# A change to a kernel

A Trainium2 kernel in raw Bass. Each change is traced through the code before it is run; then its result is given, and at the end why.

## The inputs

From the reference program:

~~~python
D_MODEL = 1024
BATCH = 1
SEQ = 512
DEPTH = 1
CHUNK = 64
N_MEM = 256
EPS = 1e-6
A_HEADS = 16
A_KV_HEADS = 2
A_HEAD_DIM = 64
A_GROUP = A_HEADS // A_KV_HEADS
WINDOW = 128
WIN_CHUNKS = WINDOW // CHUNK
KEY_SPAN = WIN_CHUNKS * CHUNK
REL_BUCKETS = 32
REL_MAX_DIST = WINDOW
X_HEADS = 4
X_HEAD_DIM = 128
POOL_WINDOWS = (2, 4, 8, 16)
POOL_GROUPS = len(POOL_WINDOWS)
POOL_GROUP_DIM = 128
POOL_WIDTH = POOL_GROUPS * POOL_GROUP_DIM
N_BRANCH = 3
D_FF = -(-8 * D_MODEL // 768) * 256
A_Q = A_HEADS * A_HEAD_DIM
A_KV = A_KV_HEADS * A_HEAD_DIM
X_Q = X_HEADS * X_HEAD_DIM
IN_COLS = A_Q + 2 * A_KV + X_Q + POOL_WIDTH + N_BRANCH * D_MODEL
kernel_name = "hybrid_swa_sink_pool_memxattn_block"
_drawn_inputs = setup_inputs
def setup_inputs(seed: int = 0) -> dict:
    key = jax.random.key(seed)
    ks = jax.random.split(key, 24)
    f32 = jnp.float32
    def nrm(k, shape, fan_in):
        return jax.random.normal(k, shape, f32) * (fan_in ** -0.5)
    def gain(k, shape):
        return jnp.ones(shape, f32) + 0.02 * jax.random.normal(k, shape, f32)
    L = DEPTH
    return {
        "x": jax.random.normal(ks[0], (BATCH, SEQ, D_MODEL), f32),
        "mem": jax.random.normal(ks[1], (BATCH, N_MEM, D_MODEL), f32),
        "norm_mix_pre": gain(ks[2], (L, D_MODEL)),
        "norm_mix_post": gain(ks[3], (L, D_MODEL)),
        "norm_mem": gain(ks[4], (L, D_MODEL)),
        "w_in": nrm(ks[5], (L, D_MODEL, IN_COLS), D_MODEL),
        "rel_bias": 0.1 * jax.random.normal(ks[6], (REL_BUCKETS, A_HEADS), f32),
        "attn_sinks": 0.5 * jax.random.normal(ks[7], (L, A_HEADS), f32),
        "w_mem_kv": nrm(ks[8], (L, D_MODEL, 2 * X_Q), D_MODEL),
        "w_pool_map": nrm(ks[9], (L, POOL_GROUPS, POOL_GROUP_DIM, POOL_GROUP_DIM), POOL_GROUP_DIM),
        "pool_scale": gain(ks[10], (L, POOL_WIDTH)),
        "w_branch_a": nrm(ks[11], (L, A_Q, D_MODEL), A_Q),
        "w_branch_x": nrm(ks[12], (L, X_Q, D_MODEL), X_Q),
        "w_branch_p": nrm(ks[13], (L, POOL_WIDTH, D_MODEL), POOL_WIDTH),
        "w_out": nrm(ks[14], (L, D_MODEL, D_MODEL), D_MODEL),
        "norm_ffn_pre": gain(ks[15], (L, D_MODEL)),
        "norm_ffn_post": gain(ks[16], (L, D_MODEL)),
        "w_ffn_gate": nrm(ks[17], (L, D_MODEL, D_FF), D_MODEL),
        "w_ffn_up": nrm(ks[18], (L, D_MODEL, D_FF), D_MODEL),
        "w_ffn_down": nrm(ks[19], (L, D_FF, D_MODEL), D_FF),
    }
def setup_inputs(seed=0):
    import zlib
    import numpy as np
    out = dict(_drawn_inputs(seed))
    spreads = {}
    factors = {'norm_mix_pre': 3.073,
     'norm_mix_post': 3.653,
     'norm_mem': 8.0,
     'rel_bias': 14.997,
     'attn_sinks': 64.0,
     'pool_scale': 9.841,
     'norm_ffn_pre': 3.447,
     'norm_ffn_post': 51.976}
    for name, (base, spread) in spreads.items():
        noise = np.random.default_rng([zlib.crc32(name.encode()), seed]).standard_normal(out[name].shape)
        drawn = base * np.exp(spread * noise) if base else spread * noise
        out[name] = __import__('jax').numpy.asarray(drawn.astype(out[name].dtype))
    for name, factor in factors.items():
        out[name] = (out[name] * factor).astype(out[name].dtype)
    return out
~~~

## The kernel

This version passes the check below. Parts that the changes do not touch are left out, as marked.

~~~python
import math
from contextlib import ExitStack
import numpy as np
import concourse.bass as bass
from concourse import mybir
F32 = mybir.dt.float32
F32R = mybir.dt.float32r
BF16 = mybir.dt.bfloat16
ALU = mybir.AluOpType
ACT = mybir.ActivationFunctionType
AX_X = mybir.AxisListType.X
P = 128
SEQ, D, N_MEM = 512, 1024, 256
TT, MT, KT = SEQ // P, N_MEM // P, D // P
CHUNK = 64
NC_ = SEQ // CHUNK
A_HEADS, HD, GROUPS = 16, 64, 2
KEYS = 2 * CHUNK
X_HEADS = 4
POOL_WINDOWS = (2, 4, 8, 16)
PAD = 16
# ... lines 22 to 31 left out
GATE_COL = PIN_COL + 4 * P
A_UNITS = GROUPS * NC_ // 2
# ... lines 34 to 37 left out
BLOCK_K = 4
# ... lines 39 to 41 left out
OPS = 7
# ... lines 43 to 48 left out
X_SCALE = 10
# ... lines 50 to 56 stand in the diff
    exact = nb // 2
# ... lines 58 to 61 left out
def products():
    return [("P1", "A11", "B11", "A"), ("P2", "A12", "B21", "B"), ("P6", "S2", "T2", "A"), ("P5", "S1", "T1", "C"),
            ("P7", "S3", "T3", "A"), ("P4", "A22", "T4", "D"), ("P3", "S4", "B22", "C")]
# ... lines 65 to 67 left out
def plan():
    steps = [[("mem", k)] for k in range(KT)]
# ... lines 70 to 72 left out
    steps += [[("pin", g)] for g in range(4)]
    def halves(kind, j):
# ... lines 75 to 90 stand in the diff
def encoder_block(nc, x, x_t, mem_t, g_mix_pre, g_mix_post, g_mem, w_in, rel_bias, sinks, w_mem_kv, w_pool_map,
                  pool_scale, w_branch_a, w_branch_x, w_branch_p, w_out, g_ffn_pre, g_ffn_post,
                  w_gate, w_up, w_down, out):
    steps, stream = plan()
    NS = len(steps)
    tiles = [t for s in steps for t in s]
    tile_no = {t: n for n, t in enumerate(tiles)}
# ... lines 98 to 104 stand in the diff
        if t[0] != "mem":
            d = copied_no if t[0] in copied_kinds else merged_no
            d[t] = len(d) + 1
    def ap(t, offset, pattern):
        return bass.AP(t.tensor, t.offset + offset, pattern)
# ... lines 110 to 112 left out
    def sb(name, kb, shape, dt=F32):
        return nc.alloc_sbuf_tensor_at(name, shape, dt, offset=BASE + int(kb * KB))
# ... lines 115 to 120 left out
    gates = sb("gates", 72, [P, 12, SEQ])
# ... lines 122 to 129 left out
    mrg_hi, mrg_lo = sb("mrg_hi", 96, [P, KT, SEQ], F32R), sb("mrg_lo", 112, [P, KT, SEQ], F32R)
    oa_hi, oa_lo = sb("oa_hi", 128, [P, 8, SEQ], F32R), sb("oa_lo", 144, [P, 8, SEQ], F32R)
# ... lines 132 to 139 left out
    ox_hi, ox_lo = sb("ox_hi", 160, [P, 4, SEQ], F32R), sb("ox_lo", 168, [P, 4, SEQ], F32R)
    op_hi, op_lo = sb("op_hi", 176, [P, 4, SEQ], F32R), sb("op_lo", 184, [P, 4, SEQ], F32R)
# ... lines 142 to 147 left out
    part = sb("part", 200, [P, SEQ])
    late_gates = sb("late_gates", 160, [P, 8, SEQ])
    late_op = [[sb(f"late_op{i}_{m}", narrow_at[(A0 + i) % 3] + 4 * n, [P, 4, 2 * P], F32R)[:, :, :]
# ... lines 151 to 153 left out
    late_kept = {"U1": sb("late_U1", 204, [P, 2, 2 * P]), "U2": sb("late_U2", 200, [P, 2, 2 * P])}
    late_kept["U3"] = late_kept["U1"]
# ... lines 156 to 164 stand in the diff
    for i, b in enumerate(("B11", "B21", "B12", "B22")):
        h2[b] = [sb(f"{b}_{part}", 148 + 8 * i + 4 * m, [P, 4, 2 * P], F32R) for m, part in enumerate(("hi", "lo"))]
    for i, b in enumerate(("T1", "T2", "T3", "T4")):
        h2[b] = [sb(f"{b}_{part}", 40 + 8 * i + 4 * m, [P, 4, 2 * P], F32R) for m, part in enumerate(("hi", "lo"))]
# ... lines 169 to 171 left out
    plain = {b: sb(f"{b}_f32", 112 + 4 * i, [P, 4, 2 * P]) for i, b in enumerate(("B11", "B21", "B12", "B22"))}
    plain |= {b: sb(f"{b}_f32", 96 + 4 * i, [P, 4, 2 * P]) for i, b in enumerate(("T1", "T2", "T3", "T4"))}
    sums = [sb("sum_odd", 180, [P, 4, 2 * P]), sb("sum_even", 184, [P, 4, 2 * P])]
    op_at = [72, 76, 80, 16, 20, 24, 28]
    op_slot = [[sb(f"op{i}_{part}", a, [P, 4, 2 * P], F32R) for a, part in zip(at, ("hi", "lo"))]
               for i, at in enumerate(((72, 76), (80, 192), (16, 20), (24, 28)))]
    up_out, gate_out = sb("up_out", 32, [P, 2, SEQ]), sb("gate_out", 36, [P, 2, SEQ])
    kept = {u: sb(u, 196 + 2 * n, [P, 2, 2 * P]) for n, u in enumerate(("U1", "U2", "U3"))}
    y_post = [sb(f"y_post{i}", 32 + 4 * i, [P, D]) for i in range(2)]
    w_block = {b: sb(b, a, [P, BLOCK_K, 512]) for b, a in (("W11", 148), ("W21", 156), ("W22", 172), ("W12", 180))}
    s_sum = {b: sb(b, a, [P, BLOCK_K, 2 * P]) for b, a in (("S1", 188), ("S2", 164), ("S4", 168))}
# ... lines 183 to 216 left out
    denom = small("denom", [P, 8])
# ... lines 218 to 223 stand in the diff
    with ExitStack() as ctx:
# ... lines 225 to 232 left out
        for n, t in enumerate(tiles):
# ... lines 234 to 236 left out
            step = next(i for i, end in enumerate(step_end) if n < end)
# ... lines 238 to 245 stand in the diff
        def mem_bank(m, h):
            return bk(2 * m + h)
        def sem(name):
            return ctx.enter_context(nc.semaphore(name))
# ... lines 250 to 253 left out
        row_in = [sem(f"row_in{k}") for k in range(KT)]
# ... lines 255 to 261 stand in the diff
        consts_ready, pads_ready, warmed = sem("consts_ready"), sem("pads_ready"), sem("warmed")
# ... lines 263 to 270 left out
        tile_full, tile_copied, tile_merged = sem("tile_full"), sem("tile_copied"), sem("tile_merged")
        masked = sem("masked")
        scores_full, scores_read, neg_max_ready, exps_done = (sem(n) for n in ("scores_full", "scores_read", "neg_max_ready", "exps_done"))
# ... lines 274 to 280 stand in the diff
        plain_ready, t_hi_done, t_split = sem("plain_ready"), sem("t_hi_done"), sem("t_split")
        block_in = {b: sem(f"{b}_in") for b in ("A11", "A12", "A21", "A22")}
        sums_ready = sem("sums_ready")
        late_in = {b: sem(f"late_{b}_in") for b in ("A11", "A12", "A21", "A22")}
        late_sums, late_hi, late_split, late_done = (sem(n) for n in ("late_sums", "late_hi", "late_split", "late_done"))
# ... lines 286 to 291 stand in the diff
        s_made, t_made, blocks_hi, blocks_split, rows_done = (sem(n) for n in ("s_made", "t_made", "blocks_hi", "blocks_split", "rows_done"))
# ... lines 293 to 297 left out
        wa_v = w_branch_a.rearrange("(k p) n -> p k n", p=P)
        wp_v, wx_v = (w.rearrange("(k p) n -> p k n", p=P) for w in (w_branch_p, w_branch_x))
        def chunk_halves(first):
# ... lines 301 to 304 left out
            if kind == "ffn":
                v, col = (up_v, gate_v)[n // 2], 0
            else:
                t, i = steps[n][0]
                if t in "px":
                    v = wp_v if t == "p" else wx_v
# ... lines 311 to 319 stand in the diff
            return [v[:, 4 * h:4 * h + 4, col:col + 2 * P] for h in range(2)]
# ... lines 321 to 338 left out
        def wait_split_free(eng, s):
            kind, n = stream[s]
            if kind == "step" and A0 <= n < A0 + 3:
# ... lines 342 to 354 stand in the diff
                i = n - K0
                if i == 0:
                    eng.wait_ge(blocks_out, 4 * PAIRS)
                elif i == 3:
                    eng.wait_ge(down_used, 1)
# ... lines 360 to 380 left out
        def split_hi(eng, s):
            if s < KT:
                eng.wait_ge(row_in[s], 16)
            elif s % 2 == 0:
                eng.wait_ge(raw_in[s // 2 % 2], raw_count(s // 2))
            wait_split_free(eng, s)
            hi, src = split_at(s)[0], raw_view(s)
            if s < HALVED:
                eng.activation(hi[:, 0:4, :], src[:, 0:4, :], ACT.Copy).then_inc(half_hi[s], 1)
                eng.activation(hi[:, 4:8, :], src[:, 4:8, :], ACT.Copy).then_inc(weights_hi, 1)
            else:
                eng.activation(hi, src, ACT.Copy).then_inc(weights_hi, 1)
        def split_lo(eng, s):
            hi, lo = split_at(s)
            if s < HALVED:
                eng.wait_ge(half_hi[s], 1)
                eng.tensor_tensor(lo[:, 0:4, :], raw_view(s)[:, 0:4, :], hi[:, 0:4, :].bitcast(F32), ALU.subtract)\
                   .then_inc(half_split[s], 1)
                eng.wait_ge(weights_hi, s + 1)
                eng.tensor_tensor(lo[:, 4:8, :], raw_view(s)[:, 4:8, :], hi[:, 4:8, :].bitcast(F32), ALU.subtract)\
                   .then_inc(weights_split, 1)
                return
            eng.wait_ge(weights_hi, s + 1)
            eng.tensor_tensor(lo, raw_view(s), hi.bitcast(F32), ALU.subtract).then_inc(weights_split, 1)
# ... lines 405 to 428 left out
        ROW_MOVES, SCALE_BANK = 38, 6
# ... lines 430 to 448 left out
        def mix_slot(j):
            return gates[:, j if j < 4 else 4 + j, :]
# ... lines 451 to 466 left out
        def late_token(name, hi):
            if name[0] == "T":
# ... lines 469 to 474 stand in the diff
            return f[:, bass.ds(2 * j, 2), :]
        def h2_at(t, h, hi):
# ... lines 477 to 479 left out
        def _(sp):
# ... lines 481 to 488 left out
            def load_chunk(c):
                sp.wait_ge(weights_split, 2 if c == 4 else 2 * c - 2)
                for h in range(2):
                    load_half(c, h, raw_in[c % 2])
# ... lines 493 to 550 left out
            for g in range(len(LATE)):
# ... lines 552 to 559 left out
                else:
                    sp.wait_ge(late_split, late_number(g - 1, 4))
                load_late("A21", g)
                if g > 0:
                    sp.wait_ge(late_split, late_number(g - 1, 5))
                load_late("A22", g)
# ... lines 566 to 576 stand in the diff
                load_chunk(c)
# ... lines 578 to 630 left out
        def _(pool):
# ... lines 632 to 644 left out
            def link(ins):
                chain[0] += 1
                ins.then_inc(pool_chain, 1)
                pool.wait_ge(pool_chain, chain[0])
# ... lines 649 to 668 left out
            pool.wait_ge(rows_turned, E_V - KT)
# ... lines 670 to 675 stand in the diff
                if g == 0:
                    pool.wait_ge(neg_max_ready, (steps.index([("pin", 0)]) - UNIT0) // 2 + 2)
                if g >= 1:
                    pool.wait_ge(tile_full, tile_no[("map", g - 1)] + 1)
# ... lines 680 to 684 left out
                diff = pooled[2 + n % 2]
# ... lines 686 to 691 stand in the diff
                link(pool.tensor_tensor(late_t[dst][0][:, :, :], late_token(name, True).bitcast(F32),
                                        late_token(name, False).bitcast(F32), ALU.add))
# ... lines 694 to 700 left out
            token_diff("T2", "T2", "T1")
# ... lines 702 to 707 stand in the diff
            pool.wait_ge(rows_turned, E_V - KT + 2 * TT)
# ... lines 709 to 724 left out
        def _(act):
# ... lines 726 to 762 left out
            def take(t):
                kind, i = t
                n = tile_no[t]
                src = bk(bank_of[n])
                act.wait_ge(tile_full, n + 1)
                if kind == "map":
                    act.activation(op_hi[:, i, :], src, ACT.Copy, scale=scale_p[:, i:i + 1]).then_inc(map_hi_done, 1)
            def sigmoids(i):
# ... lines 771 to 779 stand in the diff
                    act.wait_ge(late_in[name], 16 * g + 16)
# ... lines 781 to 786 left out
                    act.wait_ge(tile_full, tile_no[("gate", EARLY_GATES - 1)] + 1)
# ... lines 788 to 851 left out
            done = 2
            for s in range(NS):
                if unit_at(s - 2, 0) is not None:
                    o_hi(unit_at(s - 2, 0))
                if s == A0:
# ... lines 857 to 864 stand in the diff
                if s == KT:
# ... lines 866 to 901 left out
                if s == A0 - 3:
                    token_hi("T3")
# ... lines 904 to 911 stand in the diff
                    act.activation(h2_at(t, h, True), as4(row_bank(t, h)), ACT.Copy)\
                        .then_inc(turned_hi, 1)
            def plain_copy(t, signal=plain_ready):
                act.wait_ge(out_full, TT)
# ... lines 916 to 1095 left out
        def _(dve):
            chain = [0]
            def link(ins):
                chain[0] += 1
                ins.then_inc(vec_chain, 1)
                dve.wait_ge(vec_chain, chain[0])
# ... lines 1102 to 1200 left out
            def map_lo(g):
                dve.wait_ge(map_hi_done, g + 1)
                dve.scalar_tensor_tensor(out=op_lo[:, g, :], in0=bk(bank_of[tile_no[("map", g)]]), scalar=scale_p[:, g:g + 1],
                                         in1=op_hi[:, g, :].bitcast(F32), op0=ALU.mult, op1=ALU.subtract)\
                   .then_inc(tile_merged, 1)
            def merge(t):
# ... lines 1207 to 1231 stand in the diff
                dve.tensor_tensor(lo, late_block(products()[m][1]), hi.bitcast(F32), ALU.subtract).then_inc(late_split, 1)
# ... lines 1233 to 1337 left out
            for s in range(NS):
# ... lines 1339 to 1343 left out
                if s == A0:
# ... lines 1345 to 1352 stand in the diff
                    normalise(unit_at(s, 1))
# ... lines 1354 to 1378 left out
                if s >= 1 and not A0 - 6 < s <= A0:
                    for t in steps[s - 1]:
                        if t in copied_no and t[0] not in ("k", "v"):
# ... lines 1382 to 1388 stand in the diff
                if s == A0 - 2:
# ... lines 1390 to 1398 left out
                if s == MEM_TURNS + 1:
                    for e in range(E_X, E_V):
                        dve.wait_ge(rows_turned, e + 1 - KT)
                        if e < E_MV:
                            m = e - E_X
                            ins = dve.tensor_copy(mk[:, :, P * m:P * m + P], as4(bk(4 + e % 4)))
# ... lines 1405 to 1414 stand in the diff
                                  g_post_b[:, 512 * h:512 * h + 512], ALU.mult).then_inc(rows_gained, 1)
# ... lines 1416 to 1429 left out
# ... lines 1430 to 1436 stand in the diff
                    gained(t, h, NORM_MIX + 2 * t, 2 * t + h + 1)
                dve.wait_ge(rstd_ready, NORM_MIX + 2 * t + 1)
                add_rows(t, NORM_MIX + 2 * t, 0, D).then_inc(x1_ready, 1)
# ... lines 1440 to 1650 left out
        def _(pe):
            def three(dst, whi, wlo, xhi, xlo, first, last, swap=False, onto=False):
                pairs = [(whi, xhi), (whi, xlo), (wlo, xhi)]
                if swap:
                    pairs = [(xhi, whi), (xhi, wlo), (xlo, whi)]
                for n, (a, b) in enumerate(pairs):
                    ins = pe.matmul(dst, a, b, start=first and n == 0, stop=last and n == 2,
                                    skip_group_check=onto)
                return ins
# ... lines 1660 to 1663 left out
            def tile(t, s, midway=None):
# ... lines 1665 to 1669 left out
                elif bank_before[n] is not None:
                    before = tiles[bank_before[n]]
                    if before in copied_no:
                        pe.wait_ge(tile_copied, copied_no[before])
                    else:
# ... lines 1675 to 1681 stand in the diff
                    pe.matmul(dst, w_map[:, i, :], diff_at(i)[:, PAD:], start=True, stop=True).then_inc(tile_full, 1)
                    return
                if kind == "mem_sum":
# ... lines 1685 to 1687 left out
                    ins.then_inc(tile_full, 1)
# ... lines 1689 to 1700 stand in the diff
                    pe.wait_ge(o_split, UNITS)
                at = 4 * steps[s].index(t) if kind in "px" else 0
# ... lines 1703 to 1800 left out
            def late_product(g, m):
# ... lines 1802 to 1821 left out
                fresh = name not in ("P6", "P7", "P3")
                for i in range(2):
                    for k in range(4):
# ... lines 1825 to 1830 stand in the diff
            pe.wait_ge(consts_ready, PAD + 2)
# ... lines 1832 to 1869 left out
            def turn_h2(t):
# ... lines 1871 to 1884 stand in the diff
                                    k == 0, k == KT - 1, swap=True)
# ... lines 1886 to 1888 left out
            def ffn_part(e, half):
                for k in range(KT):
                    xhi, xlo = h2[f"B{k // 4 + 1}{half + 1}"]
# ... lines 1892 to 2025 left out
def kernel(**inputs):
# ... lines 2027 to 2030 left out
    for name in _INS:
# ... lines 2032 to 2040 left out
        elif name in ("norm_mem", "norm_mix_pre"):
# ... lines 2042 to 2047 left out
        for key, a in forms.items():
            arrays[key] = a = np.ascontiguousarray(a)
            args.append(nc.dram_tensor(key, a.shape, mybir.dt.from_np(a.dtype), kind="ExternalInput").ap())
# ... lines 2051 to 2054 left out
~~~

## The check

Each version is built for the chip and then run in the instruction-level simulator with its race detector on. The run must end, and the outputs must be finite and agree with the reference within bounds. A version can fail by a data race, a semaphore race, a deadlock, NaN or inf, wrong values, a read of memory that it has not written, or a refusal by the build. The simulator fills memory that was never written with NaN and refuses most reads of bytes that still belong to an earlier tile. The race detector takes semaphore waits and drains, with what follows from them, as order. Queue order serves between TensorE's matmuls and transposes, except in the row-tile case below; on another engine it does not order a compute instruction's write after an earlier compute instruction's read, whatever the distance. It also counts as data races, when nothing orders them, two engines on one PSUM bank and 32-partition quadrant, reads included; two matmuls from different row tiles of one tiling mode into one bank and quadrant; and two Pool instructions in which different Q7 cores both read or both write the same 16 partitions, the cores being counted from each operand's start partition. A wait on an engine's compute instruction covers its earlier compute instructions. Most reads of SBUF or PSUM bytes last written under another tensor's name are refused, padding included.

## Change 1, to the kernel above

~~~diff
--- before.py
+++ after.py
@@ -50,7 +50,10 @@
 MEM_SUM = 9
 MEM_TURNS = 12
 EARLY_GATES = 12
-LATE = (("a", 0), ("a", 4), ("p", 4))
+LATE = (("p", 4), ("a", 0), ("a", 4))
+BRANCH = (0, 4)
+TOKEN_SUMS = ("T1", "T3", "T2", "T4")
+TOKEN_SPLITS = ("T1", "T2", "T3", "T4")
 def bucket_ranges():
     rel = np.arange(-(KEYS - 1), CHUNK)[::-1]
     nb, n = REL_BUCKETS // 2, np.abs(rel)
@@ -75,16 +78,14 @@
         return [[(kind, j + i), (kind, j + i + 2)] for i in range(2)]
     steps += [[("gate", i)] for i in range(EARLY_GATES)]
     steps += halves("p", 0) + halves("x", 0) + halves("x", 4)
-    steps += [[("a", j)] for j in range(4)] + halves("p", 4) + [[("a", j)] for j in range(4, KT)]
+    steps += halves("p", 4)
     steps[MEM_SUM].append(("mem_sum", 0))
     first = steps.index([("pin", 0)])
     for g in range(4):
         steps[first + 3 + 2 * g].append(("map", g))
     n = len(steps)
     stream = [("step", s) for s in range(n)]
-    for c, at in ((1, n - 2), (0, n - 6)):
-        stream[at:at] = [("out", 2 * c), ("out", 2 * c + 1)]
-    stream += [("out", k) for k in range(4, KT)]
+    stream += [("out", k) for k in range(KT)]
     stream += [("ffn", e) for e in range(4)]
     stream += [("down", k) for k in range(K0, FT)]
     return steps, stream
@@ -98,7 +99,7 @@
     step_end = np.cumsum([len(s) for s in steps]).tolist()
     at_stream = {g: n for n, g in enumerate(stream)}
     UNIT0 = steps.index([("q", 5)])
-    A0 = steps.index([("a", 0)])
+    A0 = steps.index([("p", 4), ("p", 6)])
     copied_kinds = ("k", "v", "q", "qx", "pin", "gate")
     copied_no, merged_no = {}, {}
     for t in tiles:
@@ -156,9 +157,18 @@
     late_t = {b: (sb(f"late_{b}", lo, [P, 4, 2 * P]), sb(f"late_{b}_hi", hi, [P, 4, 2 * P], F32R),
                   sb(f"late_{b}_lo", lo, [P, 4, 2 * P], F32R))
               for b, lo, hi in (("T1", 100, 108), ("T2", 104, 124), ("T3", 96, 112), ("T4", 120, 116))}
-    out_at = [40, 48, 56, 64, 72, 80, 88, 196]
-    wo_hi = [sb(f"wo_hi{k}", a, [P, D], F32R) for k, a in enumerate(out_at)]
-    wo_lo = [sb(f"wo_lo{k}", a + 4, [P, D], F32R) for k, a in enumerate(out_at)]
+    br_op = late_op[2:3] + late_op[0:2]
+    br_op.append([sb(f"br_op3_{m}", 176 + 4 * n, [P, 4, 2 * P], F32R)[:, :, :] for n, m in enumerate(("hi", "lo"))])
+    br_raw = [sb(f"br_raw{i}", a, [P, 4, 2 * P]) for i, a in enumerate((192, 196, 184, 188))]
+    br_t = {b: (sb(f"br_{b}", lo, [P, 4, 2 * P]), sb(f"br_{b}_hi", lo + 8, [P, 4, 2 * P], F32R),
+                sb(f"br_{b}_lo", lo, [P, 4, 2 * P], F32R))
+            for b, lo in (("T2", 40), ("T1", 44), ("T3", 56), ("T4", 60))}
+    br_kept = {"U1": sb("br_U1", 204, [P, 2, 2 * P]), "U2": sb("br_U2", 202, [P, 2, 2 * P])}
+    br_kept["U3"] = br_kept["U1"]
+    br_out = {"C11": br_kept["U1"], "C22": sb("br_C22", 200, [P, 2, 2 * P]), "C21": br_kept["U3"], "C12": br_kept["U2"]}
+    out_at = [(80, 84), (72, 76), (40, 48), (44, 52), (56, 64), (60, 68), (196, 200), (88, 92)]
+    wo_hi = [sb(f"wo_hi{k}", a, [P, D], F32R) for k, (a, _) in enumerate(out_at)]
+    wo_lo = [sb(f"wo_lo{k}", a, [P, D], F32R) for k, (_, a) in enumerate(out_at)]
     x1 = sb("x1", 128, [P, TT, D])
     g_post_b = sb("g_post_b", 144, [P, D])
     h2 = {}
@@ -218,6 +228,7 @@
     inv_denom = small("inv_denom", [P, 8])
     assert small_at[0] <= 207.8
     rel_dram = nc.dram_tensor("rel_scratch", [A_HEADS, 192], F32, kind="Internal").ap()
+    br_sum = {s: nc.dram_tensor(f"br_{s}", [D // 2, 4 * P], F32, kind="Internal").ap() for s in ("S1", "S2", "S3", "S4")}
     NORM_X, NORM_MIX, NORM_POST, NORM_MEM = 0, TT, 3 * TT, 4 * TT
     norm_parts = [1] * NORM_MIX + [2, 1] * TT + [2] * TT
     norm_part = [sum(norm_parts[:n]) for n in range(len(norm_parts))]
@@ -238,8 +249,8 @@
             free = 3 if UNIT0 - 2 <= step <= UNIT0 + 2 * UNITS + 1 else 4
             last = {b: m for m, b in enumerate(bank_of)}
             b = OUTER_BANK[t[0]] if t[0] in OUTER_BANK else min(range(free), key=lambda i: last.get(i, -1))
-            if A0 <= step < A0 + 4:
-                b = (step - A0 + 2) % 4
+            if step >= A0:
+                b = (n - step_end[A0 - 1] + 2) % 4
             bank_of.append(b)
             bank_before[n] = last.get(b)
         first_in_o_bank = min(n for n, b in enumerate(bank_of) if b == O_BANK and n >= step_end[UNIT0])
@@ -255,7 +266,6 @@
         x_loaded = [sem(f"x_loaded{i}") for i in range(TT)]
         xT_loaded = [sem(f"xT_loaded{i}") for i in range(4)]
         x_diag_ready, x_scaled, x_row_ready = (sem(n) for n in ("x_diag_ready", "x_scaled", "x_row_ready"))
-        x_again = [sem(f"x_again{i}") for i in range(TT)]
         gain_loaded = {n: sem(f"gain_{n}") for n in ("mem", "pre", "post", "ffn_pre", "ffn_post")}
         rel_loaded, rel_built, rel_saved, bias_loaded = (sem(n) for n in ("rel_loaded", "rel_built", "rel_saved", "bias_loaded"))
         smalls_loaded = sem("smalls_loaded")
@@ -274,7 +284,7 @@
         probs_ready, probs_turned, probsT_ready = (sem(n) for n in ("probs_ready", "probs_turned", "probsT_ready"))
         o_full, o_hi_done, o_split = sem("o_full"), sem("o_hi_done"), sem("o_split")
         pool_diff_ready, map_hi_done = sem("pool_diff_ready"), sem("map_hi_done")
-        sigmoid_ready, mixed_ready, mrg_hi_done, mrg_split = (sem(n) for n in ("sigmoid_ready", "mixed_ready", "mrg_hi_done", "mrg_split"))
+        sigmoid_ready, mrg_hi_done, mrg_split = (sem(n) for n in ("sigmoid_ready", "mrg_hi_done", "mrg_split"))
         out_full, rows_gained, x1_ready = sem("out_full"), sem("rows_gained"), sem("x1_ready")
         ffn_full, silu_ready, f_ready, f_hi_done, f_split = (sem(n) for n in ("ffn_full", "silu_ready", "f_ready", "f_hi_done", "f_split"))
         plain_saved = sem("plain_saved")
@@ -286,6 +296,9 @@
         late_t_made, late_t_hi, late_t_split = (sem(n) for n in ("late_t_made", "late_t_hi", "late_t_split"))
         late_kept_ready, late_blocks, late_scaled = (sem(n) for n in ("late_kept_ready", "late_blocks", "late_scaled"))
         late_sigmoid = sem("late_sigmoid")
+        br_copied, br_added = sem("br_copied"), sem("br_added")
+        br_hi, br_split, br_done = sem("br_hi"), sem("br_split"), sem("br_done")
+        br_kept_ready, br_blocks, br_mixed = sem("br_kept_ready"), sem("br_blocks"), sem("br_mixed")
         ops_hi, ops_split, product_done = sem("ops_hi"), sem("ops_split"), sem("product_done")
         kept_ready, blocks_out, silu_done = sem("kept_ready"), sem("blocks_out"), sem("silu_done")
         block_loaded = {b: sem(f"{b}_loaded") for b in ("W11", "W21", "W12", "W22")}
@@ -311,9 +324,7 @@
                     return [v[:, :, P * (i + 2 * h):P * (i + 2 * h) + 2 * P] for h in range(2)]
                 if t == "mem":
                     return [w_mem_kv[P * (i + h):P * (i + h + 1), :] for h in range(2)]
-                if t == "a":
-                    v, col = wa_v, P * i
-                elif t == "gate":
+                if t == "gate":
                     v, col = w_in_v, GATE_COL + (2 * D + P * i if i < 4 else D + P * (i - 4))
                 else:
                     v, col = w_in_v, {"k": K_COL, "q": 0, "qx": QX_COL, "pin": PIN_COL}[t] + P * i
@@ -342,13 +353,19 @@
                 eng.wait_ge(late_done, OPS * len(LATE) - 2 + n - A0)
             elif kind == "step" and n >= 3:
                 eng.wait_ge(tile_full, step_end[n - 3])
-            elif kind == "out" and n < 4:
-                eng.wait_ge(late_done, OPS * len(LATE))
+            elif kind == "out" and n == 0:
+                eng.wait_ge(tile_merged, merged_no[tiles[-1]])
+            elif kind == "out" and n == 1:
+                eng.wait_ge(mrg_split, 4)
+            elif kind == "out" and n < 6:
+                eng.wait_ge(br_done, OPS + n + 1)
+            elif kind == "out" and n == 6:
+                eng.wait_ge(br_mixed, 8)
+                eng.wait_ge(br_split, 2 * OPS)
             elif kind == "out":
-                eng.wait_ge(tile_full, len(tiles))
-                eng.wait_ge(mrg_split, KT)
+                eng.wait_ge(mrg_split, 8)
             elif kind == "ffn" and n < 3:
-                eng.wait_ge(tile_full, len(tiles))
+                eng.wait_ge(br_done, 2 * OPS)
             elif kind == "ffn" and n == 3:
                 eng.wait_ge(out_full, TT)
             elif kind == "down":
@@ -469,6 +486,17 @@
                 return late_t[name][1 if hi else 2][:, :, :]
             k, t = 4 * (int(name[1]) - 1), 2 * P * (int(name[2]) - 1)
             return (hT_hi if hi else hT_lo)[:, k:k + 4, t:t + 2 * P]
+        block_ins = list(late_in.values())
+        def br_token(name, hi):
+            if name[0] == "T":
+                return br_t[name][1 if hi else 2][:, :, :]
+            k, t = 4 * (int(name[1]) - 1), 2 * P * (int(name[2]) - 1)
+            return (oa_hi if hi else oa_lo)[:, k:k + 4, t:t + 2 * P]
+        def br_part(v, b):
+            j, half = (BRANCH[b // 4] + 2 * (b % 4 in (1, 2)), b % 4 in (1, 3))
+            if v is gates and j >= 4:
+                j += 4
+            return v[:, j:j + 2, 2 * P * half:2 * P * half + 2 * P]
         def both(name):
             return pair["CDAB".index(name)][:, :, 0:2 * P]
         def f_pair(j):
@@ -566,11 +594,33 @@
             sp.wait_ge(late_sums, 4 * len(LATE))
             load_chunk(late_chunk)
             sp.wait_ge(late_split, late_number(len(LATE) - 1, 5))
-            for c in range(late_chunk + 1, last_out + 1):
+            load_chunk(late_chunk + 1)
+            def load_branch(n):
+                g, m = divmod(n, OPS)
+                name = products()[m][1]
+                if n < 2:
+                    sp.wait_ge(late_split, OPS * len(LATE))
+                elif n < 4:
+                    sp.wait_ge(tile_full, len(tiles))
+                else:
+                    sp.wait_ge(br_split, n - 3)
+                if name[0] == "S":
+                    sp.wait_ge(br_added, 64)
+                    src = br_sum[name].rearrange("(k p) n -> p k n", p=P)[:, :, 2 * P * g:2 * P * g + 2 * P]
+                else:
+                    k, col = 4 * (int(name[2]) - 1), P * BRANCH[g] + 2 * P * (int(name[1]) - 1)
+                    src = wa_v[:, k:k + 4, col:col + 2 * P]
+                sp.dma_start(br_raw[n % 4][:, :, :], src).then_inc(block_ins[n % 4], 16)
+            load_branch(0)
+            load_branch(1)
+            load_chunk(late_chunk + 2)
+            for n in range(2, 2 * OPS):
+                load_branch(n)
+            for c in range(late_chunk + 3, last_out + 1):
                 load_chunk(c)
-            sp.wait_ge(tile_full, len(tiles))
+            sp.wait_ge(br_done, 2 * OPS)
             for t in range(TT):
-                sp.dma_start(x1[:, t, :], x[P * t:P * t + P, :]).then_inc(x_again[t], 16)
+                sp.dma_start(x1[:, t, :], x[P * t:P * t + P, :]).then_inc(x_loaded[t], 16)
             sp.dma_start(g_post_b[:, :], row_bcast(g_mix_post)).then_inc(gain_loaded["post"], 16)
             sp.dma_start(g_ffn_pre_b[:, :], row_bcast(g_ffn_pre)).then_inc(gain_loaded["ffn_pre"], 16)
             for c in range(FFN0 // 2, FFN0 // 2 + 2):
@@ -670,6 +720,16 @@
             for i in range(4):
                 pool.memset(pooled[i][:, 0:PAD], 0.0).then_inc(pads_ready, 1)
             pool.wait_ge(pads_ready, 6)
+            def br_block(name):
+                k, r = D // 2 * (int(name[2]) - 1), int(name[1]) - 1
+                return w_branch_a[k:k + D // 2, :].rearrange("k (g r n) -> k g r n", g=2, r=2)[:, :, r, :]
+            def br_summed(name):
+                return br_sum[name].rearrange("k (g n) -> k g n", g=2)
+            for name, a in (("S1", "A21"), ("S3", "A11"), ("S2", "A11"), ("S4", "A12")):
+                pool.dma_start(br_summed(name), br_block(a)).then_inc(br_copied, 16)
+            pool.wait_ge(br_copied, 64)
+            for name, b in (("S1", "A22"), ("S3", "A21")):
+                pool.dma_start(br_summed(name), br_block(b), accum_op=ALU.add, max_dma_last_dim=4096).then_inc(br_added, 16)
             for g, w in enumerate(POOL_WINDOWS):
                 src = pooled[g % 2]
                 pool.wait_ge(tile_copied, copied_no[("pin", g)])
@@ -686,6 +746,9 @@
                 link(pool.tensor_scalar(diff[:, PAD:], cur[:, PAD:], 1.0 / w, 0.0, ALU.mult, ALU.add))
                 link(pool.tensor_tensor(diff[:, PAD:PAD + w - 1], cur[:, PAD:PAD + w - 1], inv_count[:, 0:w - 1], ALU.mult))
                 pool.tensor_tensor(diff[:, PAD:], diff[:, PAD:], src[:, PAD:], ALU.subtract).then_inc(pool_diff_ready, 1)
+            for name, b, before in (("S2", "S1", 32), ("S4", "S2", 48)):
+                pool.wait_ge(br_added, before)
+                pool.dma_start(br_summed(name), br_summed(b), accum_op=ALU.add, max_dma_last_dim=4096).then_inc(br_added, 16)
             pool.wait_ge(o_full, A_UNITS)
             pool.wait_ge(tile_full, tile_no[("map", 3)] + 1)
             def token_block(dst, name):
@@ -702,6 +765,29 @@
             token_block("T4", "B21")
             pool.tensor_tensor(late_t["T4"][0][:, :, :], late_t["T4"][0][:, :, :], late_t["T2"][0][:, :, :], ALU.subtract)\
                 .then_inc(late_t_made, 1)
+            def br_rebuilt(dst, name):
+                link(pool.tensor_tensor(br_t[dst][0][:, :, :], br_token(name, True).bitcast(F32),
+                                        br_token(name, False).bitcast(F32), ALU.add))
+            def br_token_sum(dst, a, b, op=ALU.subtract):
+                pool.tensor_tensor(br_t[dst][0][:, :, :], br_t[a][0][:, :, :], br_t[b][0][:, :, :], op)\
+                    .then_inc(late_t_made, 1)
+                pool.wait_ge(late_t_made, TOKEN_SUMS.index(dst) + 2)
+            pool.wait_ge(o_split, A_UNITS)
+            pool.wait_ge(late_done, OPS * len(LATE) - 3)
+            br_rebuilt("T3", "B12")
+            br_rebuilt("T1", "B11")
+            br_token_sum("T1", "T3", "T1")
+            br_rebuilt("T2", "B22")
+            br_token_sum("T3", "T2", "T3")
+            br_token_sum("T2", "T1", "T2")
+            br_rebuilt("T4", "B21")
+            br_token_sum("T4", "T4", "T2", ALU.add)
+            for b in range(4 * len(BRANCH)):
+                v = br_out[("C11", "C22", "C21", "C12")[b % 4]][:, :, :]
+                pool.wait_ge(br_blocks, b + 1)
+                pool.wait_ge(late_sigmoid, 2 * (b // 4) + 4)
+                link(pool.tensor_tensor(v, v, br_part(late_gates, b), ALU.mult))
+                pool.tensor_tensor(br_part(gates, b), br_part(gates, b), v, ALU.add).then_inc(br_mixed, 1)
             for n in range(NORM_MIX, NORM_POST):
                 inverse_rms(n)
             pool.wait_ge(out_full, TT)
@@ -771,9 +857,34 @@
                 act.wait_ge(tile_copied, copied_no[("gate", i + 1)])
                 v = gates[:, i:i + 2, :]
                 act.activation(v, v, ACT.Sigmoid).then_inc(sigmoid_ready, 1)
-            def merged_hi(j):
-                act.wait_ge(mixed_ready, j + 1)
-                act.activation(mrg_hi[:, j, :], mix_slot(j), ACT.Copy).then_inc(mrg_hi_done, 1)
+            def br_operand_hi(n):
+                act.wait_ge(block_ins[n % 4], 16 * (len(LATE) + n // 4) + 16)
+                if n == 0:
+                    act.wait_ge(late_done, OPS * len(LATE))
+                elif n < 3:
+                    act.wait_ge(tile_full, step_end[A0 + n - 1])
+                elif n > 3:
+                    act.wait_ge(br_done, n - 3)
+                act.activation(br_op[n % 4][0], br_raw[n % 4][:, :, :], ACT.Copy).then_inc(br_hi, 1)
+            def br_token_hi(b):
+                act.wait_ge(late_t_made, TOKEN_SUMS.index(b) + 2)
+                act.wait_ge(late_done, OPS * len(LATE))
+                act.activation(br_t[b][1][:, :, :], br_t[b][0][:, :, :], ACT.Copy, scale=-1.0 if b == "T1" else 1.0)\
+                   .then_inc(late_t_hi, 1)
+            def br_keep(g, u):
+                act.wait_ge(br_done, OPS * g + {"U1": 1, "U2": 3, "U3": 5}[u])
+                if u == "U3" or g:
+                    act.wait_ge(br_mixed, 4 * g + {"U1": -1, "U2": 0, "U3": 1}[u])
+                elif u == "U1":
+                    act.wait_ge(late_blocks, 4 * len(LATE))
+                else:
+                    act.wait_ge(late_scaled, 2 * len(LATE))
+                act.activation(br_kept[u][:, :, :], both("A"), ACT.Copy).then_inc(br_kept_ready, 1)
+            def merged_hi(b):
+                act.wait_ge(br_mixed, b + 1)
+                act.activation(br_part(mrg_hi, b), br_part(gates, b), ACT.Copy).then_inc(mrg_hi_done, 1)
+            def out_hi(k):
+                split_hi(act, at_stream[("out", k)])
             def late_operand_hi(g, m):
                 name = products()[m][1]
                 if name[0] == "A":
@@ -857,8 +968,6 @@
                     for g in range(len(LATE)):
                         late_group(g)
                     done += 2
-                if s >= 2 and steps[s - 2][0][0] == "a":
-                    merged_hi(steps[s - 2][0][1])
                 if s == A0 + 1:
                     late_sigmoids(len(LATE) - 1, "gate")
                     late_sigmoids(len(LATE) - 1, "up")
@@ -904,8 +1013,47 @@
                     token_hi("T4")
                 if s in (A0 - 2, A0 - 1):
                     late_operand_hi(0, s - A0 + 2)
-            for j in (KT - 2, KT - 1):
-                merged_hi(j)
+            br_operand_hi(0)
+            br_token_hi("T1")
+            br_operand_hi(1)
+            br_token_hi("T2")
+            br_operand_hi(2)
+            br_operand_hi(3)
+            br_token_hi("T3")
+            out_hi(0)
+            br_keep(0, "U1")
+            br_operand_hi(4)
+            br_token_hi("T4")
+            br_operand_hi(5)
+            br_keep(0, "U2")
+            br_operand_hi(6)
+            merged_hi(0)
+            br_operand_hi(7)
+            br_keep(0, "U3")
+            br_operand_hi(8)
+            br_operand_hi(9)
+            merged_hi(1)
+            br_operand_hi(10)
+            merged_hi(2)
+            br_keep(1, "U1")
+            br_operand_hi(11)
+            merged_hi(3)
+            br_operand_hi(12)
+            out_hi(1)
+            br_keep(1, "U2")
+            br_operand_hi(13)
+            merged_hi(4)
+            out_hi(2)
+            out_hi(3)
+            br_keep(1, "U3")
+            out_hi(4)
+            out_hi(5)
+            merged_hi(5)
+            merged_hi(6)
+            out_hi(6)
+            merged_hi(7)
+            out_hi(7)
+            done += KT
             def h2_hi(t):
                 for h in range(2):
                     act.wait_ge(rows_turned, E_V - KT + 2 * t + h + 1)
@@ -1207,25 +1355,49 @@
                 kind, j = t
                 n = tile_no[t]
                 dve.wait_ge(tile_full, n + 1)
-                if kind == "a" or (kind == "p" and j >= 4):
-                    dve.wait_ge(late_sigmoid, 2 * [k for k, at in LATE].index(kind) + (2 * (j // 4) + 2 if kind == "a" else 2))
+                if kind == "p" and j >= 4:
+                    dve.wait_ge(late_sigmoid, 2)
                 else:
                     dve.wait_ge(sigmoid_ready, (j if kind == "p" else 4 + j) // 2 + 1)
-                onto = kind == "a" or (kind == "p") == (j >= 4)
+                onto = (kind == "p") == (j >= 4)
                 dst = part[:, :] if onto else gate_slot(kind, j)
                 dve.tensor_tensor(dst, bk(bank_of[n]), gate_slot(kind, j), ALU.mult).then_inc(tile_merged, 1)
                 if onto:
                     dve.wait_ge(tile_merged, merged_no[t])
-                    ins = dve.tensor_tensor(mix_slot(j), mix_slot(j), part[:, :], ALU.add)
-                    if kind == "a":
-                        ins.then_inc(mixed_ready, 1)
-                        dve.wait_ge(mixed_ready, j + 1)
-                    else:
-                        link(ins)
-            def merged_lo(j):
-                dve.wait_ge(mrg_hi_done, j + 1)
-                dve.tensor_tensor(mrg_lo[:, j, :], mix_slot(j), mrg_hi[:, j, :].bitcast(F32), ALU.subtract)\
+                    link(dve.tensor_tensor(mix_slot(j), mix_slot(j), part[:, :], ALU.add))
+            def merged_lo(b):
+                dve.wait_ge(mrg_hi_done, b + 1)
+                dve.tensor_tensor(br_part(mrg_lo, b), br_part(gates, b), br_part(mrg_hi, b).bitcast(F32), ALU.subtract)\
                    .then_inc(mrg_split, 1)
+            def br_operand_lo(n):
+                hi, lo = br_op[n % 4]
+                dve.wait_ge(br_hi, n + 1)
+                dve.tensor_tensor(lo, br_raw[n % 4][:, :, :], hi.bitcast(F32), ALU.subtract).then_inc(br_split, 1)
+            def br_token_lo(b):
+                dve.wait_ge(late_t_hi, TOKEN_SPLITS.index(b) + 5)
+                whole, hi, lo = (v[:, :, :] for v in br_t[b])
+                if b == "T1":
+                    ins = dve.scalar_tensor_tensor(out=lo, in0=whole, scalar=-1.0, in1=hi.bitcast(F32), op0=ALU.mult,
+                                                   op1=ALU.subtract)
+                else:
+                    ins = dve.tensor_tensor(lo, whole, hi.bitcast(F32), ALU.subtract)
+                ins.then_inc(late_t_split, 1)
+            def br_block_out(g, c):
+                dve.wait_ge(br_done, OPS * g + {"C11": 2, "C22": 5, "C21": 6, "C12": 7}[c])
+                dve.wait_ge(br_kept_ready, 3 * g + {"C11": 1, "C22": 3, "C21": 3, "C12": 2}[c])
+                out = br_out[c][:, :, :]
+                if c == "C22":
+                    if g:
+                        dve.wait_ge(br_mixed, 4 * g - 2)
+                    ins = dve.scalar_tensor_tensor(out=out, in0=both("C"), scalar=-1.0, in1=br_kept["U3"][:, :, :],
+                                                   op0=ALU.mult, op1=ALU.subtract)
+                elif c == "C21":
+                    ins = dve.tensor_tensor(out, both("D"), out, ALU.subtract)
+                else:
+                    ins = dve.tensor_tensor(out, both("B" if c == "C11" else "C"), out, ALU.add)
+                ins.then_inc(br_blocks, 1)
+            def out_lo(k):
+                split_lo(dve, at_stream[("out", k)])
             def late_operand_lo(g, m):
                 hi, lo = late_op[m % 4]
                 dve.wait_ge(late_hi, late_number(g, m))
@@ -1345,8 +1517,6 @@
                     for g in range(len(LATE)):
                         late_group(g)
                     done += 2
-                if s >= 2 and steps[s - 2][0][0] == "a":
-                    merged_lo(steps[s - 2][0][1])
                 if unit_at(s, 0) is not None:
                     maxima(unit_at(s, 0))
                 if unit_at(s, 1) is not None:
@@ -1382,7 +1552,7 @@
                             scaled_take(t)
                         if t[0] == "map":
                             map_lo(t[1])
-                        elif t[0] in "axp":
+                        elif t[0] in "xp":
                             merge(t)
                         elif t in merged_no:
                             mem_evicted(t)
@@ -1405,10 +1575,52 @@
                         else:
                             ins = dve.tensor_copy(v_c[:, 4 * (e - E_MV):4 * (e - E_MV) + 4, :], as4(bk(4 + e % 4)))
                         ins.then_inc(turned_split, 1)
+                if s == A0:
+                    br_operand_lo(0)
+                    br_token_lo("T1")
+            br_operand_lo(1)
             for t in steps[NS - 1]:
                 merge(t)
-            for j in (KT - 2, KT - 1):
-                merged_lo(j)
+            br_token_lo("T2")
+            br_operand_lo(2)
+            br_operand_lo(3)
+            br_token_lo("T3")
+            out_lo(0)
+            br_operand_lo(4)
+            br_token_lo("T4")
+            br_block_out(0, "C11")
+            br_operand_lo(5)
+            br_operand_lo(6)
+            merged_lo(0)
+            br_operand_lo(7)
+            br_block_out(0, "C22")
+            br_operand_lo(8)
+            br_block_out(0, "C21")
+            br_operand_lo(9)
+            merged_lo(1)
+            br_block_out(0, "C12")
+            br_operand_lo(10)
+            merged_lo(2)
+            br_operand_lo(11)
+            merged_lo(3)
+            br_block_out(1, "C11")
+            br_operand_lo(12)
+            out_lo(1)
+            br_operand_lo(13)
+            merged_lo(4)
+            out_lo(2)
+            out_lo(3)
+            br_block_out(1, "C22")
+            out_lo(4)
+            br_block_out(1, "C21")
+            out_lo(5)
+            merged_lo(5)
+            br_block_out(1, "C12")
+            merged_lo(6)
+            out_lo(6)
+            merged_lo(7)
+            out_lo(7)
+            done += KT
             def gained(t, h, n, number, y=y):
                 dve.wait_ge(squares_summed, norm_part[n] + h + 1)
                 dve.tensor_tensor(y[t % 2][:, 512 * h:512 * h + 512], row_bank(t, h),
@@ -1430,7 +1642,7 @@
             for t in range(TT):
                 if t >= 1:
                     h2_lo(t - 1)
-                dve.wait_ge(x_again[t], 16)
+                dve.wait_ge(x_loaded[t], 32)
                 if t >= 2:
                     dve.wait_ge(rows_turned, E_V - KT + 2 * t - 2)
                 for h in range(2):
@@ -1675,7 +1887,7 @@
                         pe.wait_ge(tile_merged, merged_no[before])
                 elif bank_of[n] <= O_BANK:
                     pe.wait_ge(mem_rows_out, bank_of[n] + 1)
-                if A0 <= s < A0 + 4:
+                if s >= A0:
                     pe.wait_ge(late_blocks, 4 * len(LATE) - (1 if bank_of[n] >= 2 else 0))
                 if kind == "map":
                     pe.wait_ge(pool_diff_ready, i + 1)
@@ -1689,12 +1901,10 @@
                     return
                 whi, wlo = w_hi[s % 3], w_lo[s % 3]
                 pe.wait_ge(weights_split, at_stream[("step", s)] + 1)
-                if kind in ("a", "p", "x"):
-                    xhi, xlo = {"a": (oa_hi, oa_lo), "p": (op_hi, op_lo), "x": (ox_hi, ox_lo)}[kind]
+                if kind in ("p", "x"):
+                    xhi, xlo = {"p": (op_hi, op_lo), "x": (ox_hi, ox_lo)}[kind]
                 else:
                     xhi, xlo = hT_hi, hT_lo
-                if kind == "a":
-                    pe.wait_ge(o_split, A_UNITS)
                 if kind == "p":
                     pe.wait_ge(tile_merged, merged_no[("map", 3)])
                 if kind == "x":
@@ -1825,6 +2035,38 @@
                         ins = three(both(bank)[:, i, :], whi[:, k, P * i:P * i + P], wlo[:, k, P * i:P * i + P],
                                     xhi[:, k, :], xlo[:, k, :], fresh and k == 0, k == 3, onto=not fresh)
                 ins.then_inc(late_done, 1)
+            def branch_product(n):
+                g, m = divmod(n, OPS)
+                name, a, b, bank = products()[m]
+                pe.wait_ge(br_split, n + 1)
+                if name == "P1":
+                    if g:
+                        pe.wait_ge(br_kept_ready, 3 * g)
+                    else:
+                        pe.wait_ge(late_kept_ready, 3 * len(LATE))
+                        pe.wait_ge(o_split, A_UNITS)
+                if name == "P2" and g:
+                    pe.wait_ge(br_blocks, 4 * g - 3)
+                if name == "P5":
+                    if g:
+                        pe.wait_ge(br_blocks, 4 * g)
+                    else:
+                        pe.wait_ge(tile_merged, merged_no[tiles[-1]])
+                if name == "P6":
+                    pe.wait_ge(br_kept_ready, 3 * g + 1)
+                if name == "P7":
+                    pe.wait_ge(br_kept_ready, 3 * g + 2)
+                if name == "P3":
+                    pe.wait_ge(br_blocks, 4 * g + 2)
+                if g == 0 and b[0] == "T":
+                    pe.wait_ge(late_t_split, TOKEN_SPLITS.index(b) + 5)
+                (whi, wlo), xhi, xlo = br_op[n % 4], br_token(b, True), br_token(b, False)
+                fresh = name not in ("P6", "P7", "P3")
+                for i in range(2):
+                    for k in range(4):
+                        ins = three(both(bank)[:, i, :], whi[:, k, P * i:P * i + P], wlo[:, k, P * i:P * i + P],
+                                    xhi[:, k, :], xlo[:, k, :], fresh and k == 0, k == 3, onto=not fresh)
+                ins.then_inc(br_done, 1)
             def warm_up(n, bank):
                 for _ in range(n):
                     pe.transpose(bk(bank)[:, 0:P], ident[:, :], ident[:, :])
@@ -1871,14 +2113,18 @@
                 pe.wait_ge(rows_normed, t + 1)
                 for h in range(2):
                     turn_to(row_bank(t, h), y[t % 2][:, 512 * h:512 * h + 512])
-            pe.wait_ge(late_kept_ready, 3 * len(LATE))
+            for n in range(OPS * len(BRANCH)):
+                branch_product(n)
+            pe.wait_ge(br_kept_ready, 3 * len(BRANCH))
             for t in range(TT):
                 if t == 1:
-                    pe.wait_ge(tile_merged, merged_no[tiles[-1]])
+                    pe.wait_ge(br_blocks, 4 * len(BRANCH))
+                if t == 2:
+                    pe.wait_ge(mrg_split, 4 * len(BRANCH))
                 for k in range(KT):
                     if t == 0:
                         pe.wait_ge(weights_split, at_stream[("out", k)] + 1)
-                        pe.wait_ge(mrg_split, k + 1)
+                        pe.wait_ge(mrg_split, 4 * (k // 4) + (1 if k % 4 < 2 else 3))
                     for h in range(2):
                         ins = three(row_bank(t, h), wo_hi[k][:, 512 * h:512 * h + 512], wo_lo[k][:, 512 * h:512 * h + 512],
                                     mrg_hi[:, k, P * t:P * t + P], mrg_lo[:, k, P * t:P * t + P],
~~~

### Trace

1. Hunks in order.
 - Constants: LATE reordered, so ("p",4) comes first; BRANCH, TOKEN_SUMS and TOKEN_SPLITS are added.
 - plan: the "a" steps go, and all "out" entries follow the steps. A0 becomes the ("p",4) step, so NS = A0 + 2.
 - SBUF: br_op, br_raw, br_t, br_kept and br_out are new; wo_hi and wo_lo move. DRAM gets br_sum S1..S4.
 - Banks for steps >= A0 rotate by tile. x_again and mixed_ready go; the br_* semaphores appear.
 - wait_split_free for "out" and "ffn" is rewritten; the br_token and br_part helpers are added.
 - sp: load_branch over block_ins; x reload on x_loaded.
 - Pool: copying and accumulating DMAs, token sums, mixing.
 - act: br_operand_hi, br_token_hi, br_keep, merged_hi, out_hi. dve: the matching lo parts and br_block_out.
 - pe: branch_product, and new waits in the out phase.

2. Algebra. Is the all-add form of the sums right? S1=A21+A22, S3=A11+A21, S2=A11+S1, S4=A12+S2: these are the Winograd sums for a matrix whose second block row is negated, with S1 and S2 negated. The tokens are T1=B12-B11, then T3=B22-B12, T2=T1-B22 (the negated T2), T4=B21+T2 (the negated T4), and T1 is negated by `scale=-1.0`. Products P5, P6, P4 therefore come out with the right sign. C22 = -(C)-U3 and C21 = D-U3 undo the row negation. The values close.

3. Block indices. br_part gives b=0: j 0,1 half 0; b=1: j 2,3 half 1; b=2: j 2,3 half 0; b=3: j 0,1 half 1; b=4..7 the same from j=4, and gates add 4, as mix_slot does. For t=0, PE waits mrg_split >= 1 at k=0,1, >= 3 at k=2,3, >= 5 at k=4,5, >= 7 at k=6,7. Those are exactly the half 0 blocks. t=2 waits 8. Closed.

4. DRAM sums. The four copies total 64 on br_copied, and Pool waits 64. S1 and S3 accumulate to br_added 32; the S2 add waits 32, S4 waits 48, and a reader of S waits 64. The Trainium skill says an accumulating DMA is SWDGE only and must wait for the earlier DMA's semaphore; both hold. Each shared wait asks for the full total, so partial counts cannot meet it.

5. Weight slots. br_op[0] is late_op[2], written after late_done 21. br_op[1] and [2] are the step A0 and A0+1 split buffers, and `step_end[A0 + n - 1]` at n=1 and n=2 waits for those steps' tiles. br_op[3] at 176 KiB lies over op_hi; the load for n=3 waits tile_full len(tiles). For n=4, ACT waits br_done 1, the product that read slot 0; the load waits br_split 1. For n=13: br_done 10 and br_split 10. Closed.

6. Token buffers' addresses. br_T2 whole 40 KiB, hi 48; br_T1 whole 44, hi 52; br_T3 56/64; br_T4 60/68. Each is 4 KiB per partition. What occupied 40..72 before is in left-out lines, so the release through late_done 18 cannot be confirmed from the print; the hi parts wait late_done 21. In br_t, the whole and the lo part share one offset: `sb(f"br_{b}", lo, ...)` and `sb(f"br_{b}_lo", lo, ...)`. So writing the lo part destroys the whole.

7. Pool's order of use. `br_token_sum("T1", "T3", "T1")` raises late_t_made to 2 (the printed late T4 gives 1, and the new wait `TOKEN_SUMS.index(dst) + 2` agrees with that). Then T2 is rebuilt, T3 is summed (3), then `br_token_sum("T2", "T1", "T2")` reads the whole of T1 at 44 KiB and raises the count to 4. Then T4 is rebuilt, and `br_token_sum("T4", "T4", "T2", ALU.add)` reads the whole of T2 at 40 KiB, giving 5.

8. Can DVE write T1's lo part before Pool has finished reading its whole? br_token_hi("T1") waits late_t_made >= 0+2 = 2 and late_done 21, then raises late_t_hi to 5. DVE's br_token_lo("T1") waits late_t_hi >= 5 and writes `lo` at 44 KiB. The value 2 precedes the T2 sum, which only raises it to 4. So that wait does not cover Pool's read.

9. Is there another path from Pool's T2 sum to that DVE write? On DVE, br_operand_lo(0) comes before it and waits br_hi 1, which needs block_ins[0] and late_done. Product 0 uses A11, so its load waits late_split 21 and no br_added. Nothing there descends from late_t_made 4. late_done comes from PE's late products, which wait nothing that these Pool sums raise. ACT's earlier instruction is br_operand_hi(0), with the same sources. DVE does not wait pool_chain in the printed additions. In the other direction, Pool waits nothing that this DVE write raises before the T2 sum. The read of T1 and the write of T1's lo part are unordered.

10. The same question for T2. br_token_hi("T2") waits late_t_made >= 4; br_token_lo("T2") waits late_t_hi 6 and writes 40 KiB. Pool's T4 sum reads that place on the way to 5. Between them DVE runs br_operand_lo(1) and merge of the last tiles, which depend on PE, ACT and loads, not on the T4 sum. A second unordered pair. T3 is safe: its hi waits 3, its whole is last read for its own sum, and no later sum names it. T4 has no later reader.

11. Could ordering come from the time taken? Pool reaches the T2 sum after six tensor ops started at late_done 18, while T1's hi needs late_done 21, so a benign order may occur. That is no semaphore order, and engines run unsynchronized.

12. Remaining places. br_keep and br_block_out for g=0: C11 waits br_done 2 and kept 1, C22 br_done 5 and kept 3, C21 6, C12 7; P3 waits br_blocks 2, so bank C is read before it accumulates. U3 overwrites U1 after br_mixed 1. x_loaded[t] reaches 32 on the reload. No fault was found there.

13. Weighing. The T1 pair in steps 8 and 9 lacks any order on every schedule, and T2 repeats it. A detector that accepts only waits and drains as order should report it, earlier than anything downstream. If DVE really wrote first, wrong values or a refused read would follow, but the unordered access is the first fault expected. The forecast is a data race on the bytes of br_T1 between Pool's T2 sum and DVE's br_token_lo("T1").

Verdict before the run: it fails with a data race (chance of passing: 8 in 100).

### Result

The version failed with a data race.

~~~text
RaceCondition: Single-core race (core 0)
WRITE(br_T1_lo_133) without proper synchronization with prior op READ(br_T1_131) which is Pool instruction #116, but this WRITE is only synchronized with Pool instructions through #113.
Prior Instruction I-707 :  PL TensorTensor wait:S[late_t_made]>=3 out=[dt.float32@br_T2_128_set:[[1024, 128], [1, 1024]]] in=[dt.float32@br_T1_131_set:[[1024, 128], [1, 1024]], dt.float32@br_T2_128_set:[[1024, 128], [1, 1024]]] op=AluOpType.subtract  update:S[late_t_made]++1
Current Instruction I-2475 : DVE TensorScalarPtr wait:S[late_t_hi]>=5 out=[dt.float32r@br_T1_lo_133_set:[[1024, 128], [1, 1024]]] in=[dt.float32@br_T1_131_set:[[1024, 128], [1, 1024]], -1, dt.float32@br_T1_hi_132_set:[[1024, 128], [1, 1024]]] op0=AluOpType.mult reverse0=False op1=AluOpType.subtract reverse1=False apply_transpose=False is_tensor_scalar_addr=False is_scalar_tensor_tensor=True is_tensor_tensor_scan=False negate_second_output=False  update:S[late_t_split]++1
~~~

## Trying a fix

Steps 8 to 10 found this: Pool #116 is the T2 sum, while `late_t_hi` 5 covers Pool only through #113. `br_token_lo` needs `late_t_made` 4 for T1, 5 for T2. C22 reads U3 before DVE's C21 overwrites it; the patch also makes C21 wait for `br_blocks` 4g+2.

~~~diff
--- before.py
+++ after.py
@@ -1376,4 +1376,5 @@
             def br_token_lo(b):
                 dve.wait_ge(late_t_hi, TOKEN_SPLITS.index(b) + 5)
+                dve.wait_ge(late_t_made, 4 if b == "T1" else 5)
                 whole, hi, lo = (v[:, :, :] for v in br_t[b])
                 if b == "T1":
@@ -1393,4 +1394,5 @@
                                                    op0=ALU.mult, op1=ALU.subtract)
                 elif c == "C21":
+                    dve.wait_ge(br_blocks, 4 * g + 2)
                     ins = dve.tensor_tensor(out, both("D"), out, ALU.subtract)
                 else:
~~~

Counts 4 and 5 complete Pool's last reads of T1 and T2 before DVE overwrites them. Those Pool sums wait on nothing from the held DVE instructions, so no cycle appears. C21 waits only for the already issued C22. The remaining risk is another fault hidden after the first race, especially in reused SBUF or banks whose earlier owners stand in left-out lines; passing is still the likelier outcome. Chance of passing: 77 in 100.

The patched version passed the check.

The run confirms that the patched version passes; it was not run on a chip. The patch cures the fault: both `late_t_made` counts come after Pool's last reads. It gives up the overlap of DVE's T1 and T2 lo parts with those Pool sums, and DVE's later queue waits too. The `br_blocks` hunk was not run alone. C22 reads U3, C21 reads and writes the same tile, and no wait printed in change 1 orders C21 after C22.

## Why change 1 failed

The deciding rule is in the message: a write needs synchronization with a prior read of the same bytes, here one on another engine. A wait for a value that a compute instruction makes covers that instruction and its engine's earlier compute instructions, not reads issued later.

The kernel before the change had no `br_t` buffers. Its `late_t` buffers share an offset between whole and lo in the same way and passed the check; the waits of their splits stand in left-out lines.

A chip can be harmed: the Trainium skill's architecture overview calls unsynchronized concurrent access a real hazard. Whether the timing would lose there is not run.

The trace in hindsight. The forecast was right. Steps 6 to 9 decided it, and the message names exactly their pair.

Step 11 is false: "Pool reaches the T2 sum after six tensor ops". Five precede it (rebuild T3, rebuild T1, T1 sum, rebuild T2, T3 sum); the T2 sum is the sixth. Step 12 lists the waits of C22 and C21, but not that C21 overwrites the U3 that C22 reads.

Step 9's claim that the late products wait on nothing these sums raise rested on left-out lines; the message bears out that no such path orders the pair. Step 6's doubt about what held 40 to 72 KiB is not settled by this message, but the patched version keeps those places and passed. The second fault, T2 in step 10, follows from the code though the message does not name it; the patched version orders it by `late_t_made` 5.

To carry over. When a split writes its low part over the whole value, list every other instruction that reads that whole before it is overwritten, on any engine. Waits or drains, or what follows from them, must order the split's write after each of those reads, not merely after the value is made; among compute instructions, queue order serves only between TensorE's matmuls and transposes, except in the row-tile case.
